# A change to a kernel

A Trainium2 kernel in Tile. Each change is traced through the code before it is run; then its result is given, and at the end why.

## The inputs

From the reference program:

~~~python
D_MODEL = 1024
BATCH = 1
SEQ = 1024
DEPTH = 2
N_MIXERS = 2
N_A = (DEPTH + 1) // 2
N_B = DEPTH // 2
N_META = 16
EXPAND = 2
E_CONV = EXPAND * D_MODEL
CONV_WIDTH = 3
E_MLSTM = EXPAND * D_MODEL
N_HEADS = 4
DV = E_MLSTM // N_HEADS
DK = DV // 2
QK = N_HEADS * DK
CHUNK = 64
RMS_EPS = 1e-6
kernel_name = "hybrid_shortconv_mlstm_interleaved"
_drawn_inputs = setup_inputs
def setup_inputs(seed: int = 0) -> dict:
    key = jax.random.key(seed)
    ks = jax.random.split(key, 12)
    f32 = jnp.float32
    x = jax.random.normal(ks[0], (BATCH, SEQ, D_MODEL), f32)
    meta_tokens = jax.random.normal(ks[1], (N_META, D_MODEL), f32)
    norm_w = 1.0 + 0.05 * jax.random.normal(ks[2], (DEPTH, D_MODEL), f32)
    conv_in_w = jax.random.normal(ks[3], (N_A, D_MODEL, 4 * E_CONV), f32) * D_MODEL ** -0.5
    conv_w = jax.random.normal(ks[4], (N_A, CONV_WIDTH, E_CONV), f32) * CONV_WIDTH ** -0.5
    conv_out_w = jax.random.normal(ks[5], (N_A, E_CONV, D_MODEL), f32) * E_CONV ** -0.5
    n_in = 2 * QK + 3 * E_MLSTM + 2 * N_HEADS
    mlstm_in_w = jax.random.normal(ks[6], (N_B, D_MODEL, n_in), f32) * D_MODEL ** -0.5
    i_bias = 0.1 * jax.random.normal(ks[7], (N_B, N_HEADS), f32)
    f_bias = jnp.linspace(3.0, 6.0, N_HEADS, dtype=f32)[None, :] + 0.1 * jax.random.normal(ks[8], (N_B, N_HEADS), f32)
    mlstm_gate_b = jnp.concatenate([i_bias, f_bias], axis=-1)
    mlstm_head_norm_w = 1.0 + 0.05 * jax.random.normal(ks[9], (N_B, E_MLSTM), f32)
    mlstm_out_w = jax.random.normal(ks[10], (N_B, E_MLSTM, D_MODEL), f32) * E_MLSTM ** -0.5
    final_norm_w = 1.0 + 0.05 * jax.random.normal(ks[11], (D_MODEL,), f32)
    return {"x": x, "meta_tokens": meta_tokens, "norm_w": norm_w, "conv_in_w": conv_in_w,
            "conv_w": conv_w, "conv_out_w": conv_out_w, "mlstm_in_w": mlstm_in_w,
            "mlstm_gate_b": mlstm_gate_b, "mlstm_head_norm_w": mlstm_head_norm_w,
            "mlstm_out_w": mlstm_out_w, "final_norm_w": final_norm_w}
def setup_inputs(seed=0):
    import zlib
    import numpy as np
    out = dict(_drawn_inputs(seed))
    spreads = {}
    factors = {'mlstm_head_norm_w': 4.128}
    for name, (base, spread) in spreads.items():
        noise = np.random.default_rng([zlib.crc32(name.encode()), seed]).standard_normal(out[name].shape)
        drawn = base * np.exp(spread * noise) if base else spread * noise
        out[name] = __import__('jax').numpy.asarray(drawn.astype(out[name].dtype))
    for name, factor in factors.items():
        out[name] = (out[name] * factor).astype(out[name].dtype)
    return out
~~~

## The kernel

This version passes the check below. Parts that the changes do not touch are left out, as marked.

~~~python
from contextlib import ExitStack
import concourse.bass as bass
import concourse.tile as tile
from concourse import bass_isa, mybir
from concourse._compat import with_exitstack
F32 = mybir.dt.float32
F16 = mybir.dt.float16
I32 = mybir.dt.int32
AF = mybir.ActivationFunctionType
ALU = mybir.AluOpType
AX = mybir.AxisListType
PSUM = bass.MemoryType.PSUM
DRAM = bass.MemoryType.DRAM
P = 128
D = 1024
KT = D // P
NMETA = 16
SEQ = 1024
TOK = NMETA + SEQ
TH = TOK // 2
NJ = 16
NG = 4
NH = 4
DV = 512
NC = 4
# ... lines 26 to 31 stand in the diff
UT = 7
QKV_SCALE = 2.0 ** -16
TINY = 2.0 ** -100
OPS = ("P1", "P2", "P6", "P5", "P7", "P3", "P4")
PASSES = ((0, 0), (0, 1), (1, 0))
def pair(t, *idx):
    return tuple(x[idx] for x in t)
@with_exitstack
def trunk(ctx, tc, hx, wci, wco, wqk, wv, woz, wg, wmo, cw, nw, gb, hnw, fnw, out):
    nc = tc.nc
    const = ctx.enter_context(tc.tile_pool(name="const", bufs=1))
    small = ctx.enter_context(tc.tile_pool(name="small", bufs=4))
    wraw = ctx.enter_context(tc.tile_pool(name="wraw", bufs=3))
    wsum = ctx.enter_context(tc.tile_pool(name="wsum", bufs=2))
    whl = ctx.enter_context(tc.tile_pool(name="whl", bufs=5))
    big = ctx.enter_context(tc.tile_pool(name="big", bufs=1))
    def exponent(mx, name):
        n = mx.shape[1]
        am = small.tile([P, n], F32, tag="am", name=f"am_{name}")
        nc.gpsimd.partition_all_reduce(am, mx, channels=P, reduce_op=bass_isa.ReduceOp.max)
        m1 = small.tile([P, 1], F32, tag="m1", name=f"m1_{name}")
        if n > 1:
            nc.vector.tensor_reduce(out=m1, in_=am, axis=AX.X, op=ALU.max)
            am = m1
        nc.vector.tensor_scalar(out=m1, in0=am, scalar1=TINY, scalar2=None, op0=ALU.max)
        e = small.tile([P, 1], I32, tag="e", name=f"e_{name}")
        nc.vector.tensor_scalar(out=e, in0=m1.bitcast(I32), scalar1=0x7F800000, scalar2=None, op0=ALU.bitwise_and)
        return e
    def block_scale(mx, t, name):
        e = exponent(mx, name)
        s = small.tile([P, 1], F32, tag="s", name=f"s_{name}", bufs=8)
        inv = small.tile([P, 1], F32, tag="inv", name=f"inv_{name}", bufs=8)
        nc.vector.tensor_scalar(out=s.bitcast(I32), in0=e, scalar1=-1.0, scalar2=float((254 + t) << 23), op0=ALU.mult, op1=ALU.add)
        nc.vector.tensor_scalar(out=inv.bitcast(I32), in0=e, scalar1=float(t << 23), scalar2=None, op0=ALU.subtract)
        return s, inv
    def times(a, b, name, tag="ds"):
        t = small.tile([P, 1], F32, tag=tag, name=name, bufs=8)
        nc.vector.tensor_scalar(out=t, in0=a, scalar1=b, scalar2=None, op0=ALU.mult)
        return t
    def absmax(out_, in_, axis=AX.X):
        nc.vector.tensor_reduce(out=out_, in_=in_, axis=axis, op=ALU.max, apply_absolute_value=True)
    def split(dst, raw, s, eng=None):
        hi, lo = dst
        if s is None:
            nc.scalar.copy(hi, raw)
            (eng or nc.vector).tensor_tensor(out=lo, in0=raw, in1=hi, op=ALU.subtract)
        else:
# ... lines 79 to 86 stand in the diff
            t = tuple(whl.tile([P, 2, 512], F16, tag=x, name=f"{x}{tag}_{self.name}") for x in ("whi", "wlo"))
            split(pair(t, slice(None), slice(0, n)), raw, self.s)
            for i, x in enumerate(names):
                self.ops[x] = pair(t, slice(None), i)
        def stages(self):
            name = self.name
            r1 = wraw.tile([P, 2, 512], F32, tag="raw", name=f"r1_{name}")
# ... lines 94 to 107 stand in the diff
            add(out=s34[:, 0, :], in0=r1[:, 0, :], in1=r2[:, 0, :], op=ALU.subtract)
            add(out=s34[:, 1, :], in0=r1[:, 1, :], in1=s21[:, 0, :], op=ALU.subtract)
            yield
            self.put(r1, ("P1", "P2"), "a")
            yield
            self.put(s21, ("P6", "P5"), "b")
            yield
            self.put(s34, ("P7", "P3"), "c")
            yield
            if self.a21:
                self.put(r2, ("A21", "P4"), "d")
            else:
                self.put(r2[:, 1:2, :], ("P4",), "d")
            yield
    class GateUnit:
        def __init__(self, src, name):
            self.src, self.name, self.left = src, name, 2
        def stages(self):
            raw = wraw.tile([P, 2, 512], F32, tag="raw", name=f"raw_{self.name}")[:, 0, :]
            nc.sync.dma_start(raw, self.src)
            mx = small.tile([P, 2], F32, tag="mx", name=f"mx_{self.name}")[:, 0:1]
            absmax(mx, raw)
            self.s, self.inv = block_scale(mx, WT, self.name)
            yield
            self.w = whl.tile([P, 2, 512], F16, tag="whi", name=f"whl_{self.name}").rearrange("p a (k c) -> p (a k) c", c=128)
            split((self.w[:, :, 0:64], self.w[:, :, 64:128]), raw.rearrange("p (k c) -> p k c", c=64), self.s)
            yield
    units = {}
    order = []
    def announce(key, unit):
        units[key] = unit
        order.append(unit)
    def all_stages():
        for u in order:
            for _ in u.stages():
                u.left -= 1
                yield
    prep = all_stages()
    def step():
        next(prep, None)
    def take(key):
        u = units.pop(key)
        while u.left:
            step()
        return u
    class Operands:
        def __init__(self, groups, spare=None, s=None):
            self.q = [list(q) + [None] for q, _ in groups]
            for q, t in zip(self.q, spare or [q[3] for q in self.q]):
                q[4] = t
            self.dst = [d for _, d in groups]
            self.s = s
        def hi(self, x, i, gs=None):
            for g in gs or range(len(self.q)):
# ... lines 162 to 164 left out
                else:
                    nc.scalar.activation(o, q, AF.Identity, scale=self.s)
# ... lines 167 to 170 left out
                    (eng or nc.vector).tensor_tensor(out=o, in0=q, in1=o_hi, op=ALU.subtract)
                else:
                    nc.vector.scalar_tensor_tensor(out=o, in0=q, scalar=self.s, in1=o_hi, op0=ALU.mult, op1=ALU.subtract)
        def put(self, x, i):
            for g in range(len(self.q)):
                self.hi(x, i, (g,))
                self.lo(x, i, (g,))
        def sub(self, o, a, b, eng, gs=None):
            for g in gs or range(len(self.q)):
                q = self.q[g]
                (eng or nc.vector).tensor_tensor(out=q[o], in0=q[a], in1=q[b], op=ALU.subtract)
        def t1(self, eng=None, gs=None):
            self.sub(0, 1, 0, eng, gs)
        def t2(self, eng=None):
            self.sub(4, 3, 0, eng)
        def t3(self, eng=None):
            self.sub(1, 3, 1, eng)
        def t4(self, eng=None):
            self.sub(2, 2, 4, eng)
    def moving_ops(groups, s):
        u = Operands(groups, None, s)
        u.put("P1", 0)
        u.put("P2", 2)
        u.t1()
        u.put("P3", 3)
        u.t3()
        u.t2()
        u.put("P6", 4)
        u.put("P5", 0)
        u.put("P7", 1)
        u.t4()
        u.put("P4", 2)
    def by_hand():
        e = mybir.EngineType
        return tc.manual_schedule(engines={e.Pool, e.DVE, e.Activation, e.SP})
    order_by_hand = ExitStack()
    def mm(o, lhs, rhs, start, stop):
        nc.tensor.matmul(o, lhs, rhs, start=start, stop=stop, skip_group_check=True)
    def feed(accs, w, u, nk, fresh):
        for kt in range(nk):
            for q, (a, b) in enumerate(PASSES):
# ... lines 212 to 218 stand in the diff
            for g in (2, 3) if j == NJ - 1 else (G,):
                for i in range(2):
                    announce(f"co{g}_{i}", Unit(wco[g, i], f"co{g}_{i}"))
    for hd in range(NH + 1):
        if hd == 0:
            announce("g", GateUnit(wg, "g"))
        if hd < NH:
            for which in (1, 0) if hd == 0 else (0, 1):
                announce(f"{'qk'[which]}{hd}", Unit(wqk[which, hd], f"{'qk'[which]}{hd}", which == 1))
        if hd > 0:
            for i in range(2):
                announce(f"mo{hd - 1}_{i}", Unit(wmo[hd - 1, i], f"mo{hd - 1}_{i}"))
        if hd < NH:
            for i in range(2):
                announce(f"v{hd}_{i}", Unit(wv[hd, i], f"v{hd}_{i}", True))
            for which in range(2):
                for i in range(2):
                    announce(f"{'oz'[which]}{hd}_{i}", Unit(woz[which, hd, i], f"{'oz'[which]}{hd}_{i}", layer=1))
    h = big.tile([P, KT, TOK], F32, name="h")
    nw_sb = const.tile([P, 2, KT], F32, name="nw_sb")
    nc.sync.dma_start(nw_sb, nw)
    for kt in range(KT):
        nc.sync.dma_start(h[:, kt, :TH], hx[:, kt, :TH])
    ones = const.tile([P, P], F32, name="ones")
    nc.vector.memset(ones, 1.0)
# ... lines 244 to 249 stand in the diff
    nc.vector.memset(eps, EPS)
    root = const.tile([P, 1], F32, name="root")
    nc.scalar.activation(root, eps, AF.Sqrt)
    nws, inv_u, s_u = [], [], []
    for i in range(2):
        mx = small.tile([P, 1], F32, tag="mx", name=f"mx_nw{i}")
        absmax(mx, nw_sb[:, i, :])
        s, inv = block_scale(mx, UT, f"nw{i}")
        sk = const.tile([P, 1], F32, name=f"s_u{i}")
        nc.vector.tensor_copy(sk, s)
        ik = const.tile([P, 1], F32, name=f"inv_u{i}")
        nc.vector.tensor_copy(ik, inv)
        w = const.tile([P, KT], F32, name=f"nws{i}")
        nc.vector.tensor_scalar(out=w, in0=nw_sb[:, i, :], scalar1=s, scalar2=None, op0=ALU.mult)
        nws.append(w)
        inv_u.append(ik)
        s_u.append(sk)
    class Rstd:
        def __init__(self, tmp, acc, n, blocks, name, sums=None):
            self.tmp, self.acc, self.n, self.blocks, self.name = tmp, acc, n, blocks, name
            self.sums = acc[:, 1024 - blocks :] if sums is None else sums[:, :blocks]
            self.opened = False
        def add(self, term, blocks, last):
            for i, b in enumerate(blocks):
                mm(self.sums[: self.n, b : b + 1], term[:, i * self.n : (i + 1) * self.n], ones[:, :1], not self.opened, last)
                self.opened = True
        def root(self):
            self.r = self.tmp.tile([P, self.blocks], F32, name=f"r_{self.name}")
            r = self.r[: self.n]
            nc.scalar.activation(r, self.sums[: self.n], AF.Sqrt, scale=1.0 / D, bias=eps[: self.n])
            nc.vector.reciprocal(r, r)
        def back(self, rs=None):
            n, w = self.n, self.n * self.blocks
            for b in range(self.blocks):
                row = self.r[:n, b : b + 1].broadcast_to([n, P])
                ends = [b * n] + [x for x in (512,) if b * n < x < (b + 1) * n] + [(b + 1) * n]
                for lo, hi in zip(ends, ends[1:]):
                    mm(self.acc[:, lo:hi], row, ident[:n, lo - b * n : hi - b * n], lo % 512 == 0, hi in (512, w))
            if rs is None:
                rs = self.tmp.tile([P, w], F32, name=f"rs_{self.name}")
            nc.scalar.copy(rs, self.acc[:, :w])
            return rs
    class Normed:
        def __init__(self, pool, i, cols, name, spare=None):
            self.i, self.cols = i, cols
            n = cols[0].stop - cols[0].start
            tiles = [pool.tile([P, 2, 2, 2, n], F32, name=f"u32_{name}_{r}") for r in range(2)]
            self.quarters = [[t[:, kh, :, nh, :] for kh in range(2) for nh in range(2)] for t in tiles]
            self.spare = spare or [pool.tile([P, 2, n], F32, name=f"spare_{name}_{r}") for r in range(2)]
        def tiles(self, x, gs):
            for r in gs:
                for k in range(2):
                    kt = 4 * (x // 2) + 2 * r + k
                    yield self.quarters[r][x][:, k], h[:, kt, self.cols[x % 2]], nws[self.i][:, kt : kt + 1]
        def gain(self, x, gs=(0, 1)):
            for q, hv, w in self.tiles(x, gs):
                nc.scalar.activation(q, hv, AF.Identity, scale=w)
        def scale(self, x, rs, gs=(0, 1), eng=None):
            for q, hv, w in self.tiles(x, gs):
                if eng:
                    eng.tensor_tensor(out=q, in0=q, in1=rs, op=ALU.mult)
                else:
                    nc.vector.scalar_tensor_tensor(out=q, in0=hv, scalar=w, in1=rs, op0=ALU.mult, op1=ALU.mult)
    class Squares:
        def __init__(self, pool, w, name, room=None):
            self.pool, self.w, self.name = pool, w, name
            self.room = pool.tile([P, 2, 2, w], F32, name=f"ssq_{name}") if room is None else room
            self.sums = [self.room[:, i] for i in range(2)]
            self.fresh = [True, True]
            self.late = [[], []]
            self.n = 0
        def add(self, hv, nh, eng):
            if self.fresh[nh]:
                nc.scalar.activation(self.sums[nh], hv, AF.Square)
                self.fresh[nh] = False
                return
            self.n += 1
            sq = self.pool.tile([P, 2, self.w], F32, tag="sq", name=f"sq_{self.name}_{self.n}", bufs=3)
            nc.scalar.activation(sq, hv, AF.Square)
            if eng is None:
                self.late[nh].append(sq)
            else:
                eng.tensor_tensor(out=self.sums[nh], in0=self.sums[nh], in1=sq, op=ALU.add)
        def total(self, rstd, halves=(0, 1)):
            blocks = rstd.blocks // 2
            for nh in halves:
                terms = [t[:, m] for t in [self.sums[nh]] + self.late[nh] for m in range(2)]
                for i, t in enumerate(terms):
                    rstd.add(t, range(nh * blocks, (nh + 1) * blocks), i == len(terms) - 1)
    def pool(stack, name, **kw):
        return stack.enter_context(tc.tile_pool(name=name, reuse_waits="tile", **{"bufs": 1, **kw}))
    nb_stack = ExitStack()
    with ExitStack() as l0:
        psum = pool(l0, "ps0", bufs=4, space=PSUM)
        ub_a = pool(l0, "ub0a", side="right")
        cpp = pool(l0, "cp0", bufs=4, side="right")
        t0 = ExitStack()
        ub_b = pool(t0, "ub0b")
        QW = TH // 2
        def v2(t):
            return t.rearrange("p (c n) -> p c n", c=2)
        def acc_tile(name):
            return psum.tile([P, 2, 512], F32, tag="acc", name=name)
        def flat(t):
            return t.rearrange("p c n -> p (c n)")
        def spans(acc):
            return [(acc[:, c, :QW], slice(c * QW, (c + 1) * QW)) for c in range(2)]
        def used(acc):
            return acc[:, :, :QW]
        uo0 = [tuple(p.tile([P, 7, 2, TH], F16, name=f"u0_{r}_{x}") for x in ("hi", "lo")) for r, p in enumerate((ub_a, ub_b))]
        cols = [slice(0, TH), slice(TH, TOK)]
        with ExitStack() as n0:
            nt = pool(n0, "nt0")
# ... lines 363 to 395 stand in the diff
            rstds[1].root()
            u32.scale(2, rs0, (0,))
            u.hi("P2", 2, (0,))
            u.lo("P2", 2, (0,))
            rs1 = rstds[1].back()
            u32.gain(3)
            u32.scale(3, rs1, eng=nc.gpsimd)
            u32.scale(1, rs1)
            u.t1()
            u.hi("P5", 0)
            u.t2()
            u.t3(nc.gpsimd)
            step()
            u.hi("P6", 4)
            u.lo("P6", 4)
            u.hi("P3", 3)
            u.lo("P5", 0)
            u.t4(nc.gpsimd)
            step()
            u.hi("P7", 1)
            u.lo("P7", 1)
            u.lo("P3", 3)
            step()
            u.hi("P4", 2)
            u.lo("P4", 2)
            order_by_hand.close()
        cw_sb = const.tile([P, NJ, 3], F32, name="cw_sb")
        nc.sync.dma_start(cw_sb, cw)
        gb_sb = const.tile([64, 1], F32, name="gb_sb")
        nc.sync.dma_start(gb_sb, gb)
        hnw_sb = const.tile([P, NJ], F32, name="hnw_sb")
        nc.sync.dma_start(hnw_sb, hnw)
        fnw_sb = const.tile([P, KT], F32, name="fnw_sb")
        nc.sync.dma_start(fnw_sb, fnw)
        tmp = pool(t0, "tmp0")
        gt = tuple(tmp.tile([P, 7, 2, TH], F16, name=f"g_{x}") for x in ("hi", "lo"))
        cx = tmp.tile([P, 2 + TOK], F32, name="cx")
        nc.vector.memset(cx[:, 0:2], 0.0)
        def copy_out(acc, ds, tag, name):
            t = cpp.tile([P, 528], F32, tag="cp", name=f"{tag}_{name}")[:, :TH]
            nc.scalar.activation(v2(t), used(acc), AF.Identity, scale=ds)
            return t
        def project(name, on11, on12, on21, on22):
# ... lines 439 to 441 left out
            step()
            step()
# ... lines 444 to 452 left out
            step()
# ... lines 454 to 457 left out
            step()
            run("P7", x, False)
            u3 = copy_out(x, ds, "u3", name)
            nc.gpsimd.tensor_tensor(out=u3, in0=u3, in1=p5, op=ALU.add)
# ... lines 462 to 464 left out
            step()
            run("P4", x, False)
            on21(x, ds)
        def axpy(dst, acc, ds, addend):
            nc.vector.scalar_tensor_tensor(out=v2(dst), in0=used(acc), scalar=ds, in1=v2(addend), op0=ALU.mult, op1=ALU.add)
        def conv_tile(j, g, between):
            xt = tmp.tile([P, 2, TH], F32, tag="xz", name=f"x_{j}")
            cxr = cx[:, 2:].rearrange("p (a n) -> p a n", a=2)
            c2 = []
            project(
                f"xc{j}",
# ... lines 476 to 485 left out
            nc.scalar.activation(y, cx[:, 2:], AF.Identity, scale=cw_sb[:, j, 2:3])
            for k in (1, 2):
                nc.vector.scalar_tensor_tensor(out=y, in0=cx[:, 2 - k : 2 - k + TOK], scalar=cw_sb[:, j, 2 - k : 3 - k], in1=y, op0=ALU.mult, op1=ALU.add)
            yh = y.rearrange("p (a n) -> p a n", a=2)
            zt = tmp.tile([P, 2, TH], F32, tag="xz", name=f"z_{j}")
# ... lines 491 to 504 left out
        class Lane:
            def __init__(self, ops, new, pieces, quarter):
                self.ops, self.new, self.pieces, self.quarter = ops, new, pieces, quarter
        def add_product(name, groups, inv_g, copies, hook=None):
            for un in range(2):
# ... lines 510 to 512 left out
                step()
                step()
                def run(op, lanes, accs, fresh):
                    for lane, acc in zip(lanes, accs):
                        for pieces in lane.pieces(acc):
                            for kt in range(2):
                                for q, (a, b) in enumerate(PASSES):
                                    for o, m, cols, opens in pieces:
                                        mm(
                                            o, ops[op][a][:, kt * 256 + m * P : kt * 256 + (m + 1) * P], lane.ops[op][b][:, kt, cols],
                                            fresh and opens and kt == 0 and q == 0, kt == 1 and q == 2,
                                        )
                def direct(lanes, accs, mh, nh):
                    for lane, acc in zip(lanes, accs):
                        hv = lane.quarter(un, mh, nh)
                        nc.vector.scalar_tensor_tensor(out=hv, in0=acc, scalar=ds, in1=hv, op0=ALU.mult, op1=ALU.add)
                def via_copy(lanes, accs, mh, nh, tag):
                    for i, (lane, acc) in enumerate(zip(lanes, accs)):
                        t = copies(acc, ds, f"{tag}_{name}_{un}_{i}")
                        hv = lane.quarter(un, mh, nh)
                        nc.gpsimd.tensor_tensor(out=hv, in0=hv, in1=t, op=ALU.add)
                for gi, lanes in enumerate(groups):
                    def tiles(t):
                        return [lane.new(f"{t}_{name}_{un}_{gi}_{i}") for i, lane in enumerate(lanes)]
                    def done(i, *quarters):
                        if hook:
                            hook(un, gi, i, [(nh, lane.quarter(un, mh, nh)) for mh, nh in quarters for lane in lanes])
                        elif i in (0, 1, 3):
                            step()
# ... lines 542 to 563 left out
        def whole_lane(ops, m):
            return Lane(
                ops, lambda name: used(acc_tile(name)),
                lambda acc: [[(acc[:, c], m, slice(c * QW, (c + 1) * QW), True) for c in range(2)]],
                lambda un, mh, nh: v2(h[:, mh * 4 + un * 2 + m, cols[nh]]),
# ... lines 569 to 576 left out
        def copy_two(acc, ds, name):
            n = acc.shape[2]
            t = cpp.tile([P, 528], F32, tag="cp", name=name)[:, : 2 * n].rearrange("p (a n) -> p a n", a=2)
            nc.scalar.activation(t, acc, AF.Identity, scale=ds)
# ... lines 581 to 604 left out
        for j in range(NJ):
            jj = j % 4
            if jj == 0:
                g_new = tmp.tile([P, 4, 2, TH], F32, tag="g32", name=f"g32_{j}")
                m_new = small.tile([P, 4], F32, tag="mxg", name=f"mxg_{j}", bufs=2)
# ... lines 610 to 625 left out
        um = ub.tile([P, KT, 48], F16, name="um")
# ... lines 627 to 629 left out
        nt = pool(l0, "nt1", side="right")
        sq = [Squares(nt, 264 - 8 * part, f"b{part}") for part in range(2)]
        u32 = Normed(nt, 1, halves, "b", [x.room.rearrange("p a b n -> p (a b n)")[:, : 2 * HALF].rearrange("p (a n) -> p a n", a=2) for x in sq])
        u = Operands(
            [(q, {x: pair(uo, slice(None), i, slice(2 * r, 2 * r + 2)) for i, x in enumerate(OPS)}) for r, q in enumerate(u32.quarters)],
            u32.spare,
        )
        rstds, rs = [None, None], [None, None]
        def totals(part, *nhs):
            if rstds[part] is None:
                rstds[part] = Rstd(nt, flat(acc_tile(f"psm{part}")), (88, 128)[part], (6, 4)[part], f"b{part}")
            sq[part].total(rstds[part], nhs)
        def back(part):
            rs[part] = rstds[part].back()
        def hook(un, part, i, quarters):
            late = (un, part, i) == (1, 1, 4)
            for nh, hv in quarters:
                sq[part].add(hv, nh, None if late else nc.vector if un else nc.gpsimd)
            if i == 0 and part == 0 or i in (1, 3) and part == 1 and un == 0:
                step()
            if (un, part, i) == (1, 0, 0):
                tc.keep_in_program_order(nc.scalar.activation(root, eps, AF.Sqrt))
            if (un, part, i) == (1, 1, 1):
                totals(0, 0, 1)
                rstds[0].root()
# ... lines 655 to 658 left out
        rs0 = rs[0][:, NMETA:]
        u32.gain(2)
        u32.scale(0, rs0)
        u32.scale(2, rs0, eng=nc.gpsimd)
# ... lines 663 to 665 left out
        rstds[1].root()
        u.lo("P2", 2)
        u32.gain(3)
        back(1)
        step()
        with by_hand():
            u32.scale(3, rs[1], eng=nc.gpsimd)
            u32.scale(1, rs[1])
# ... lines 674 to 678 left out
            step()
# ... lines 680 to 684 left out
            step()
# ... lines 686 to 688 left out
            step()
            u.hi("P4", 2)
            u.lo("P4", 2)
        m32 = nt.tile([P, KT, NMETA], F32, name="m32")
        nc.gpsimd.tensor_tensor(out=m32, in0=h[:, :, meta], in1=rs[0][:, None, meta].broadcast_to([P, KT, NMETA]), op=ALU.mult)
        nc.gpsimd.tensor_tensor(out=m32, in0=m32, in1=nws[1][:, :, None].broadcast_to([P, KT, NMETA]), op=ALU.mult)
        split((um[:, :, 0:NMETA], um[:, :, 32 : 32 + NMETA]), m32, None)
    psum = pool(l1, "ps1", bufs=4, space=PSUM)
    dram = l1.enter_context(tc.tile_pool(name="dram1", bufs=1, space=DRAM))
# ... lines 698 to 704 left out
    def w_tile(name):
        return tmp.tile([P, HALF], F32, tag="w", name=name, bufs=4)
    def project(name, sc, on11, on12, on21, on22, fresh_tile=w_tile, tokens_out=False, extra=None, during=None):
# ... lines 708 to 710 left out
        step()
        step()
# ... lines 713 to 723 left out
        def copy_out(acc, tag):
            t = fresh_tile(f"{tag}_{name}")
            nc.scalar.activation(t, acc, AF.Identity, scale=ds)
# ... lines 727 to 729 left out
        def axpy(acc, t):
            nc.vector.scalar_tensor_tensor(out=t, in0=acc, scalar=ds, in1=t, op0=ALU.mult, op1=ALU.add)
# ... lines 732 to 736 left out
        step()
# ... lines 738 to 743 left out
        step()
        run("P7", x, False)
        u3 = copy_out(x, "u3")
        nc.gpsimd.tensor_tensor(out=u3, in0=u3, in1=p5, op=ALU.add)
# ... lines 748 to 750 left out
        step()
# ... lines 752 to 776 left out
    def keep_acc(dst, acc):
        nc.scalar.activation(dst[0], acc, AF.Copy, scale=QKV_SCALE)
        nc.vector.scalar_tensor_tensor(out=dst[1], in0=acc, scalar=QKV_SCALE, in1=dst[0], op0=ALU.mult, op1=ALU.subtract)
    def plain(ops, mh, kt, sl=slice(0, P)):
# ... lines 781 to 783 left out
    def q_or_k(hd, which, ip=None):
# ... lines 785 to 802 left out
        def meta_k(ops):
            pm = s_tile(f"km{hd}")
            for mh in range(2):
                for kt in range(KT):
                    w = plain(ops, mh, kt)
                    first, last = mh == 0 and kt == 0, mh == 1 and kt == KT - 1
                    mm(pm[:, mh * 48 : (mh + 1) * 48], w[0], um[:, kt, :], first, False)
                    mm(pm[:, mh * 48 : mh * 48 + NMETA], w[1], um[:, kt, 0:NMETA], False, last)
            pm = pm[:, :96].rearrange("p (m n) -> p m n", m=2)
            k32 = small.tile([P, 2, NMETA], F32, tag="k32", name=f"k32_{hd}", bufs=2)
            nc.scalar.activation(k32, pm[:, :, 32:48], AF.Identity, scale=qkv)
            nc.vector.scalar_tensor_tensor(out=k32, in0=pm[:, :, 0:NMETA], scalar=qkv, in1=k32, op0=ALU.mult, op1=ALU.add)
# ... lines 815 to 824 left out
    def score_units(hd, s_q, s_k):
# ... lines 826 to 833 left out
        c = small.tile([P, 3], F32, tag="cqs", name=f"cqs{hd}", bufs=2)
        for i, top in enumerate((14 + 254, -11 + 254)):
            nc.vector.tensor_scalar(out=c[:, i : i + 1].bitcast(I32), in0=e[:, i : i + 1], scalar1=-1.0, scalar2=float(top << 23), op0=ALU.mult, op1=ALU.add)
        c_q, c_s, c_p = (c[:, i : i + 1] for i in range(3))
        nc.vector.tensor_tensor(out=c_p, in0=c_q, in1=c_s, op=ALU.mult)
        kq = small.tile([P, 1], F32, tag="kq", name=f"kq{hd}", bufs=2)
# ... lines 840 to 844 left out
    def rows3(t, src, cols, sc=None):
        hi, lo = t[0:NMETA, cols], t[64 : 64 + NMETA, cols]
        if sc is None:
            nc.scalar.copy(hi, src)
            nc.vector.tensor_tensor(out=lo, in0=src, in1=hi, op=ALU.subtract)
        else:
            nc.scalar.activation(hi, src, AF.Identity, scale=sc)
            nc.vector.scalar_tensor_tensor(out=lo, in0=src, scalar=sc, in1=hi, op0=ALU.mult, op1=ALU.subtract)
        nc.gpsimd.tensor_copy(t[32 : 32 + NMETA, cols], hi)
    def values(hd, at, during):
        v = tuple(at.tile([P, 8, DV], F16, name=f"v{x}_{hd}") for x in ("hi", "lo"))
        kv = small.tile([P, 2], F32, tag="kv", name=f"kv{hd}", bufs=2)
        for un in range(2):
# ... lines 858 to 861 left out
            def meta_v(ops):
                pm = s_tile(f"vm{hd}_{un}")[:48, : 2 * P]
                for mh in range(2):
                    for kt in range(KT):
                        w = plain(ops, mh, kt)
                        o = slice(mh * P, (mh + 1) * P)
                        first, last = mh == 0 and kt == 0, mh == 1 and kt == KT - 1
                        mm(pm[:, o], um[:, kt, :], w[0], first, False)
                        mm(pm[:NMETA, o], um[:, kt, 0:NMETA], w[1], False, last)
                v32 = w_tile(f"v32_{hd}_{un}")[:NMETA, : 2 * P]
                nc.scalar.activation(v32, pm[32:48], AF.Identity, scale=qkv[32:48])
                nc.vector.scalar_tensor_tensor(out=v32, in0=pm[:NMETA], scalar=qkv[:NMETA], in1=v32, op0=ALU.mult, op1=ALU.add)
                cols = slice(2 * un * P, 2 * (un + 1) * P)
                nc.scalar.copy(v_m[0:NMETA, cols], v32)
                nc.vector.tensor_tensor(out=v_m[32 : 32 + NMETA, cols], in0=v32, in1=v_m[0:NMETA, cols], op=ALU.subtract)
                nc.gpsimd.tensor_copy(v_m[64 : 64 + NMETA, cols], v_m[0:NMETA, cols])
# ... lines 878 to 889 left out
        km = small.tile([P, 1], F32, tag="km", name=f"km{hd}", bufs=2)
        nc.vector.tensor_tensor(out=km, in0=kv[:, 0:1], in1=kv[:, 1:2], op=ALU.min)
        fix = small.tile([P, 2], F32, tag="fix", name=f"fix{hd}", bufs=2)
# ... lines 893 to 895 left out
    class Attention:
        def __init__(self, hd, at, ac, units):
            self.hd, self.at, self.ac = hd, at, ac
            self.c_q, self.c_s, self.c_p, self.kq = units
            self.er, self.acc, self.p, self.qdc, self.kw, self.st = {}, {}, {}, {}, {}, {}
            self.num = [None] * NC
            self.s32 = n32[1][:, 0:2, :]
            self.nsum = at.tile([P, 2], F32, name=f"nsum{hd}")
        def weighted_keys(self):
# ... lines 905 to 909 left out
            for c in range(NC - 1):
# ... lines 911 to 915 left out
                for b in range(2):
                    w, src = wcol[:, 2 * c + b, hd : hd + 1], ps[:, b * 256 : (b + 1) * 256]
                    nc.scalar.activation(t[0][:, b], src, AF.Identity, scale=w)
                    nc.vector.scalar_tensor_tensor(out=t[1][:, b], in0=src, scalar=w, in1=t[0][:, b], op0=ALU.mult, op1=ALU.subtract)
# ... lines 920 to 923 left out
        def decayed_queries(self, c):
            t = tuple(self.at.tile([P, 2, CHUNK], F16, tag=f"qd{x}", name=f"qd{x}{self.hd}_{c}", bufs=2) for x in ("hi", "lo"))
            split(t, qd[:, :, (c - 1) * CHUNK : c * CHUNK], self.c_q)
            self.qdc[c] = t
        def weights(self, c):
# ... lines 929 to 943 left out
            nc.scalar.activation(p32[:, 0:CHUNK], er, AF.Exp, scale=-1.0, bias=acol[:, 2 * c, hd : hd + 1])
            nc.scalar.activation(p32[:, CHUNK:], er[:, P:], AF.Exp, scale=-1.0, bias=acol[:, 2 * c + 1, hd : hd + 1])
# ... lines 946 to 948 left out
            p = tuple(at.tile([P, CHUNK + P], F16, tag=f"p{x}", name=f"p{x}{hd}_{c}", bufs=3) for x in ("hi", "lo"))
# ... lines 950 to 952 left out
            nc.gpsimd.tensor_tensor(out=p32[:, P:CHUNK], in0=p32[:, P:CHUNK], in1=p32[:, CHUNK:], op=ALU.add)
            if c == 0:
# ... lines 955 to 957 left out
                nc.scalar.activation(m32, er[:NMETA], AF.Exp, scale=-1.0, bias=acol[:NMETA, 8, hd : hd + 1])
                nc.vector.scalar_tensor_tensor(out=m32, in0=ps[:NMETA, :CHUNK], scalar=self.c_p[:NMETA], in1=m32, op0=ALU.mult, op1=ALU.mult)
                rows3(p_m, m32, slice(None))
                nc.gpsimd.tensor_tensor(out=p32[:NMETA, :CHUNK], in0=p32[:NMETA, :CHUNK], in1=m32, op=ALU.add)
        def state(self, v, c):
# ... lines 963 to 980 left out
            t = tuple(at.tile([P, 2, DV], F16, tag=f"st{x}", name=f"st{x}{hd}_{c}", bufs=2) for x in ("hi", "lo"))
            for i in range(2):
                s32 = self.s32[:, i]
                if c > 0:
                    nc.vector.scalar_tensor_tensor(out=s32, in0=s32, scalar=decay[:, hd, c - 1 : c], in1=ps[i], op0=ALU.mult, op1=ALU.add)
# ... lines 986 to 991 left out
            if c > 0:
                nc.vector.scalar_tensor_tensor(out=nsum, in0=nsum, scalar=decay[:, hd, c - 1 : c], in1=pn, op0=ALU.mult, op1=ALU.add)
            else:
                nc.vector.tensor_copy(nsum, pn)
            nk = at.tile([P, 2], F32, tag="nk", name=f"nk{hd}_{c}", bufs=2)
            nc.vector.tensor_scalar(out=nk, in0=nsum, scalar1=self.c_p, scalar2=None, op0=ALU.mult)
            for i in range(2):
                acc = self.acc[c + 1]
                nc.vector.scalar_tensor_tensor(out=acc, in0=qd[:, i, c * CHUNK : (c + 1) * CHUNK], scalar=nk[:, i : i + 1], in1=acc, op0=ALU.mult, op1=ALU.add)
# ... lines 1001 to 1043 left out
        def norms(self, half, km):
            hd, n = self.hd, n32[half]
            pd = s_tile(f"pd{hd}_{half}")
            for c in range(2):
                mm(pd[:, c * CHUNK : (c + 1) * CHUNK], ones, self.acc[2 * half + c], c == 0, c == 1)
            ssv = w_tile(f"ssv{hd}_{half}")
            for vt in range(4):
                sq = ssv if vt == 0 else w_tile(f"sqn{hd}_{half}_{vt}")
                nc.scalar.activation(sq, n[:, vt, :], AF.Square)
                if vt > 0:
                    nc.gpsimd.tensor_tensor(out=ssv, in0=ssv, in1=sq, op=ALU.add)
            pss = s_tile(f"pss{hd}_{half}")
            nc.tensor.matmul(pss, ones, ssv, start=True, stop=True)
            em = w_tile(f"em{hd}_{half}")
            nc.sync.dma_start(em, m_d[hd : hd + 1, halves[half]].partition_broadcast(P))
            nc.scalar.activation(em, em, AF.Exp, scale=-1.0)
# ... lines 1060 to 1062 left out
            nc.scalar.activation(den, den, AF.Square, scale=km)
            nc.vector.scalar_tensor_tensor(out=den, in0=den, scalar=DV * EPS, in1=pss, op0=ALU.mult, op1=ALU.add)
            nc.vector.tensor_scalar(out=den, in0=den, scalar1=2.0 ** -106, scalar2=2.0 ** 117, op0=ALU.max, op1=ALU.min)
            nc.scalar.activation(den, den, AF.Sqrt, scale=1.0 / DV)
# ... lines 1067 to 1069 left out
    def gates_of(hd, zt, mxh, during):
        for which in range(2):
            for un in range(2):
# ... lines 1073 to 1088 left out
                def done_acc(acc, ds):
                    t = zt(f"f_{name}")
                    nc.scalar.activation(t, acc, fn, scale=ds)
# ... lines 1092 to 1104 left out
    def input_and_forget_gates(tmp):
# ... lines 1106 to 1118 left out
        gate_terms(pgm[:, :NMETA], [(k, (um[:, k, 0:NMETA], um[:, k, 32 : 32 + NMETA])) for k in range(KT)])
        gate = tmp.tile([NH, 2, TOK], F32, name="gate")
        rest = tmp.tile([NH, 2, TOK], F32, name="rest")
        for i in (1, 0):
            for c in range(3):
                to, src = ((halves[c], pg[c]) if c < 2 else (meta, pgm[:, :NMETA]))
                rows, low = slice(32 * i, 32 * i + NH), slice(64 + 32 * i, 64 + 32 * i + NH)
                nc.scalar.activation(gate[:, i, to], src[rows], AF.Identity, scale=dsg[rows], bias=gb_sb[rows])
                nc.vector.tensor_scalar(out=rest[:, i, to], in0=src[low], scalar1=dsg[low], scalar2=None, op0=ALU.mult)
            nc.gpsimd.tensor_tensor(out=gate[:, i], in0=gate[:, i], in1=rest[:, i], op=ALU.add)
# ... lines 1129 to 1132 left out
        nc.scalar.activation(ga, ga, AF.Exp, scale=-1.0)
# ... lines 1134 to 1139 left out
        nc.vector.tensor_tensor_scan(out=m, data0=logf, data1=logi, initial=0.0, op0=ALU.add, op1=ALU.max)
# ... lines 1141 to 1143 left out
        for s in seg:
            nc.vector.tensor_tensor_scan(out=b[:, s], data0=logf[:, s], data1=zero[:, : s.stop - s.start], initial=0.0, op0=ALU.add, op1=ALU.add)
# ... lines 1146 to 1150 left out
        for s in seg[1:]:
            nc.scalar.activation(i_row[:, s], e_row[:, s], AF.Exp, scale=-1.0, bias=m[:, s.start - 1 : s.start])
# ... lines 1153 to 1180 left out
    def copies(acc, ds, name):
# ... lines 1182 to 1184 left out
        nc.scalar.activation(t, acc, AF.Identity, scale=ds)
# ... lines 1186 to 1197 left out
    for hd in range(NH):
        with ExitStack() as st:
# ... lines 1200 to 1209 left out
            zp = pool(st, f"zp{hd}", bufs=8)
            mxh = small.tile([P, 8], F32, tag="mxh", name=f"mxh{hd}", bufs=2)
            gates_of(hd, lambda name: zp.tile([P, HALF], F32, tag="z", name=name), mxh, lambda: att.norms(1, km))
        with ExitStack() as st:
# ... lines 1214 to 1225 left out
            else:
# ... lines 1227 to 1232 left out
                sq = [Squares(fq, 256, "f0", qd[:, :, :HALF].rearrange("p a (m n) -> p a m n", m=2)), Squares(fq, 256, "f1")]
                nc.scalar.activation(root, eps, AF.Sqrt)
                sums = s_tile("psf")
                rstds = [Rstd(fq, s_tile(f"rf{p}"), 128, 4, f"f{p}", sums[:, 16 * p :]) for p in range(2)]
                def total(p):
                    sq[p].total(rstds[p])
                    rstds[p].root()
                def normed(p):
                    rf = rstds[p].back(w_tile(f"rs_f{p}"))
                    for kt in range(KT):
                        o = h[:, kt, halves[p]]
                        w = fnw_sb[:, kt : kt + 1]
                        if kt % 3 == 2:
                            nc.scalar.activation(o, o, AF.Identity, scale=w)
# ... lines 1247 to 1250 left out
                def hook(un, part, i, quarters):
                    for nh, hv in quarters:
                        sq[part].add(hv, nh, nc.vector if un else nc.gpsimd)
                    if i == 0 and part == 0 or i in (1, 3) and part == 1:
                        step()
                    if (un, part) == (1, 1):
                        if i == 1:
                            total(0)
# ... lines 1259 to 1261 left out
    total(1)
    normed(1)
def _layout(x, meta_tokens, norm_w, conv_in_w, conv_w, conv_out_w, mlstm_in_w, mlstm_gate_b, mlstm_head_norm_w, mlstm_out_w, final_norm_w):
# ... lines 1265 to 1267 left out
    hx = hx.T.reshape(KT, P, TOK).transpose(1, 0, 2)
# ... lines 1269 to 1271 left out
    wci = np.stack([unit(wc[:, :, :, s, j]) for j in range(NJ) for s in ([2, 1], [3, 0])])
# ... lines 1273 to 1286 left out
    wg = np.concatenate([g[:, :4], z, g[:, 4:], z], axis=1).reshape(KT, P, 64).transpose(1, 0, 2).reshape(P, KT * 64)
    cw = np.asarray(conv_w)[0].reshape(3, NJ, P).transpose(2, 1, 0)
    nw = np.asarray(norm_w).reshape(2, KT, P).transpose(2, 0, 1)
# ... lines 1290 to 1293 left out
    fnw = np.asarray(final_norm_w).reshape(KT, P).T
    return dict(hx=hx, wci=wci, wco=wco, wqk=wqk, wv=wv, woz=woz, wg=wg, wmo=wmo, cw=cw, nw=nw, gb=gb, hnw=hnw, fnw=fnw)
_INS = ["hx", "wci", "wco", "wqk", "wv", "woz", "wg", "wmo", "cw", "nw", "gb", "hnw", "fnw"]
def kernel(**inputs):
# ... lines 1298 to 1307 left out
    out = nc.dram_tensor("out_dram", (P, KT, SEQ), F32, kind="ExternalOutput").ap()
# ... lines 1309 to 1313 left out
~~~

## The check

Each version is built for the chip and then run in the instruction-level simulator with its race detector on. The run must end, and the outputs must be finite and agree with the reference within bounds. A version can fail by a data race, a semaphore race, a deadlock, NaN or inf, wrong values, a read of memory that it has not written, or a refusal by the build. The simulator fills memory that was never written with NaN and refuses most reads of bytes that still belong to an earlier tile. Tile gives a tile its slot at its first write; tiles of one tag take their slots in the order in which the code first writes them, while other ready work may be reordered; a deadlock over slots is found when the kernel is built.

## Change 1, to the kernel above

~~~diff
--- before.py
+++ after.py
@@ -26,6 +26,7 @@
 CHUNK = SEQ // NC
 EPS = 1e-6
 HALF = 512
+RISE = 18
 SPLIT0 = ((slice(0, 264), slice(264, 528)), (slice(528, 784), slice(784, 1040)))
 SPLIT1 = tuple(tuple(slice(NMETA + p * 512 + i * 256, NMETA + p * 512 + (i + 1) * 256) for i in range(2)) for p in range(2))
 WT = 12
@@ -79,8 +80,8 @@
             nc.scalar.activation(hi, raw, AF.Identity, scale=s)
             nc.vector.scalar_tensor_tensor(out=lo, in0=raw, scalar=s, in1=hi, op0=ALU.mult, op1=ALU.subtract)
     class Unit:
-        def __init__(self, src, name, a21=False, layer=None):
-            self.src, self.name, self.a21, self.layer, self.left = src, name, a21, layer, 5
+        def __init__(self, src, name, a21=False, layer=None, first=False):
+            self.src, self.name, self.a21, self.layer, self.first, self.left = src, name, a21, layer, first, 8 if first else 5
             self.ops = {}
         def put(self, raw, names, tag):
             n = raw.shape[1]
@@ -94,14 +95,20 @@
             nc.sync.dma_start(r1, self.src[:, 0:2])
             r2 = wraw.tile([P, 2, 512], F32, tag="raw", name=f"r2_{name}")
             nc.sync.dma_start(r2, self.src[:, 2:4])
+            if self.first:
+                yield
             mx = small.tile([P, 2], F32, tag="mx", name=f"mx_{name}")
             absmax(mx[:, 0:1], r1.rearrange("p a b -> p (a b)"))
             absmax(mx[:, 1:2], r2.rearrange("p a b -> p (a b)"))
+            if self.first:
+                yield
             self.s, self.inv = block_scale(mx, WT, name)
             if self.layer is not None:
                 self.ds = times(self.inv, inv_u[self.layer], f"ds_{name}")
             s21 = wsum.tile([P, 2, 512], F32, tag="sum", name=f"s21_{name}")
             s34 = wsum.tile([P, 2, 512], F32, tag="sum", name=f"s34_{name}")
+            if self.first:
+                yield
             add = nc.gpsimd.tensor_tensor
             add(out=s21[:, 1, :], in0=r2[:, 0, :], in1=r2[:, 1, :], op=ALU.add)
             add(out=s21[:, 0, :], in0=s21[:, 1, :], in1=r1[:, 0, :], op=ALU.subtract)
@@ -212,7 +219,7 @@
                 for acc, cols in accs:
                     mm(acc, w(kt)[a], u(kt, cols)[b], fresh and kt == 0 and q == 0, kt == nk - 1 and q == 2)
     for j in range(NJ):
-        announce(f"xc{j}", Unit(wci[2 * j], f"xc{j}", layer=0))
+        announce(f"xc{j}", Unit(wci[2 * j], f"xc{j}", layer=0, first=j == 0))
         announce(f"zb{j}", Unit(wci[2 * j + 1], f"zb{j}", layer=0))
         G = j // 4 - 1
         if j % 4 == 0 and j > 0 and G < 2 or j == NJ - 1:
@@ -244,6 +251,10 @@
     ident = const.tile([P, P], F32, name="ident")
     nc.vector.memset(ident, 1.0)
     nc.gpsimd.affine_select(out=ident, in_=ident, pattern=[[-1, P]], compare_op=ALU.is_equal, fill=0.0, base=0, channel_multiplier=1)
+    with tc.tile_pool(name="rise", bufs=1, space=PSUM) as p:
+        rise = p.tile([P, P], F32, name="rise")
+        for _ in range(RISE):
+            nc.tensor.matmul(rise, ones, ones, start=True, stop=True)
     ident16 = const.tile([P, P], F16, name="ident16")
     nc.gpsimd.tensor_copy(ident16, ident)
     eps = const.tile([P, 1], F32, name="eps")
@@ -363,33 +374,45 @@
             u32 = Normed(nt, 0, cols, "a")
             u = Operands([(q, {x: pair(uo0[r], slice(None), i) for i, x in enumerate(OPS)}) for r, q in enumerate(u32.quarters)], u32.spare)
             rstds = [Rstd(nt, flat(acc_tile(f"psn{nh}")), TH // 5, 5, f"a{nh}") for nh in range(2)]
-            def squares(nh, kts, pairs):
+            held = {}
+            def squares(nh, kts):
                 for kt in kts:
-                    sq = nt.tile([P, TH], F32, tag="sq", name=f"sq_a{nh}_{kt}", bufs=6)
-                    nc.scalar.activation(sq, h[:, kt, cols[nh]], AF.Square)
-                    if pairs:
-                        if kt % 2 == 0:
-                            even = sq
-                            continue
-                        nc.vector.tensor_tensor(out=sq, in0=even, in1=sq, op=ALU.add)
-                    rstds[nh].add(sq, range(5), kt == KT - 1)
+                    held[nh, kt] = nt.tile([P, TH], F32, tag="sq", name=f"sq_a{nh}_{kt}", bufs=6)
+                    nc.scalar.activation(held[nh, kt], h[:, kt, cols[nh]], AF.Square)
+            def plus(nh, a, b):
+                nc.vector.tensor_tensor(out=held[nh, b], in0=held[nh, a], in1=held[nh, b], op=ALU.add)
+            def total(nh, kts):
+                for kt in kts:
+                    rstds[nh].add(held[nh, kt], range(5), kt == KT - 1)
             order_by_hand.enter_context(by_hand())
-            squares(0, range(KT), True)
+            for kt in range(0, KT, 2):
+                squares(0, (kt, kt + 1))
+                plus(0, kt, kt + 1)
+                if kt == 2:
+                    plus(0, 1, 3)
+                if kt > 0:
+                    total(0, (kt + 1,))
             step()
             for kt in range(KT):
                 nc.sync.dma_start(h[:, kt, TH:], hx[:, kt, TH:])
             rstds[0].root()
-            squares(1, (0, 1), False)
+            squares(1, (0, 1))
+            step()
             rs0 = rstds[0].back()
-            squares(1, (2, 3), False)
-            u32.scale(0, rs0, (0, 1))
+            u32.scale(0, rs0, (0,))
+            squares(1, (2, 3))
+            total(1, range(4))
             u32.gain(2, (1,))
             u32.scale(2, rs0, (1,), nc.gpsimd)
-            step()
+            u32.scale(0, rs0, (1,))
             u.hi("P1", 0, (0,))
-            squares(1, (4, 5), False)
+            step()
+            squares(1, (4, 5))
+            step()
+            step()
             u.hi("P1", 0, (1,))
-            squares(1, (6, 7), False)
+            squares(1, (6, 7))
+            total(1, range(4, 8))
             u.lo("P1", 0)
             u.hi("P2", 2, (1,))
             u.lo("P2", 2, (1,), nc.gpsimd)
~~~

### Trace

1. The diff, hunk by hunk.
- Hunk 1 adds `RISE = 18`.
- Hunk 2 gives `Unit` a flag `first`, with `left` 8 instead of 5.
- Hunk 3 adds three `yield`s in `stages`; tags "raw", "mx", "sum", "s", "inv", "ds".
- Hunk 4 sets `first` for unit `xc0` only.
- Hunk 5 adds PSUM pool "rise", a [128,128] fp32 tile, and 18 matmuls of `ones` by `ones`.
- Hunk 6 splits `squares` into `squares`, `plus`, `total`; tag "sq" (bufs=6), `rstds[0/1].sums`, moved `u32.scale`, and `step()` calls going from 2 to 5, all inside `by_hand()`.

2. Stage count. The old `stages` has yields after `s34`, after puts "a", "b", "c" and after "d": 5, equal to the old `left`. With `first`, three more give 8, equal to the new `left`. `take` steps until `left` is 0, so `xc0` is complete when taken.

3. Step alignment. The generator moves as follows.
- First `step()`: DMAs of r1 and r2.
- Second: `absmax`.
- Third: `block_scale` and `ds`.
- Fourth: the gpsimd sums.
- Fifth: put "a".

The old two steps ended at the same point, the sums and then put "a". The three steps after line 395 issue puts "b", "c", "d" as before, so every later step lands on the stage it had.

`times(self.inv, inv_u[self.layer])` reads `inv_u[0]`, which is filled in the `for i in range(2)` loop well before the first step. `s21` and `s34` are created before a yield and first written after it, s21 first, with two slots in `wsum`.

4. The "rise" pool. `ones` is written by `nc.vector.memset(ones, 1.0)` just above. The output is 128 fp32 columns, 512 bytes, inside one 2 KiB bank. Both operands are fp32 in SBUF, the same kind as in `nc.tensor.matmul(pss, ones, ssv, start=True, stop=True)`. Each matmul has `start=True, stop=True`, so it is a closed group that overwrites, and every value is 128.

The Trainium skill, "TensorE: Matmul & The Clock Gate", states that matmuls start and end in program order. All 18 use the full array, so no row tiles are involved.

5. Does "rise" starve or collide with `ps0`? `ps0` has 4 slots of [P,2,512] fp32, that is 4 KiB or 2 banks each, 8 banks in all. The `with` block of "rise" closes before `psum = pool(l0, "ps0", ...)` opens, so the total never exceeds 8 banks. One `acc` tile reuses the bank of `rise`, and its first write follows the release of `rise`, which depends on the 18 matmuls.

Leftover written-bits: `Rstd.add` opens with `not self.opened`, that is start=True. The Trainium skill, "PSUM — Partial Sum Buffer", states that such a matmul clears the bits of the whole bank over the quadrants it writes. The sums sit at columns 1019..1023 (second bank) on `TH // 5` = 104 partitions, so all four quadrants are cleared. Blocks 1..4 then find clear bits and overwrite. `back` starts with `lo % 512 == 0`, so each bank is opened afresh. Nothing reads the 128s.

6. Half 0 by hand.
- kt=0: sq0, sq1; `plus(0,0,1)` gives held1 = s0+s1; no total.
- kt=2: held3 = s2+s3; `plus(0,1,3)` gives held3 = s0+s1+s2+s3; total(3), with start=True on block 0 and `last` False.
- kt=4: held5 = s4+s5; total(5).
- kt=6: held7 = s6+s7; total(7), where `kt == KT - 1` gives `last`.

Each of the eight squares is counted once. Five blocks of 104 cover TH = 520. `plus` is fp32 SBUF on the vector engine with both inputs starting at partition 0.

7. Half 1. `squares(1, ...)` covers (0,1), (2,3), (4,5), (6,7). `total(1, range(4))` and `total(1, range(4, 8))` add each square once, with start at kt=0 and stop at kt=7. `rstds[1].root()` comes after the second total. The squares read `h[:, kt, TH:]`, whose DMAs stand before `squares(1, (0, 1))`. `psn0` and `psn1` are different `acc` tiles, so `rstds[0].back()` clears no bit of the half-1 group.

8. Do six "sq" slots suffice under the fixed order of `by_hand()`? There are sixteen tiles, written as A0..A7, B0..B7.
- A0..A5 take the six slots.
- A0 is released by `plus(0,0,1)`; A2 and A1 by the two pluses at kt=2. A6 and A7 therefore get slots from vector work that precedes them.
- A4 and A6 are released by their pluses; A3, A5 and A7 by the matmuls of `total(0, ...)`, which depend only on those pluses.
- B0..B3 are held until `total(1, range(4))`: four slots, all freed by half-0 readers earlier in the program.
- B4 and B5 bring the count to six. B6 and B7 need two of B0..B3, released by `total(1, range(4))`, which stands earlier and waits only on B0..B3.
- B4..B7 are held until the last total: four live.

Every slot wait points at an instruction earlier in the code, also under strict rotation (B0 after A2, B1 after A3, B6 after B0), so no cycle forms.

9. Neighbours on the tensor queue. PE is not in the manual set. `back` of half 0 needs `rstds[0].r`, from the scalar Sqrt and the vector reciprocal, both of which stand above B0 in the code. The scalar copy `rs0` waits on those matmuls and precedes B2 and B3. If PE placed the matmuls on B0 and B1 ahead of `back`, these are already satisfiable. A matmul on B2 ahead of `back` would block, but B2 follows the `rs0` copy on the scalar engine, so the scheduler cannot see it ready first.

10. Quarters of `u32`. `u32.scale(0, rs0, (0,))` writes quarter 0 of group 0 and `u32.scale(0, rs0, (1,))` writes that of group 1. Both come before `u.hi("P1", 0, (0,))`, `u.hi("P1", 0, (1,))` and `u.lo("P1", 0)`. `u32.gain(2, (1,))` precedes the gpsimd `scale(2, rs0, (1,))`, which precedes `u.hi("P2", 2, (1,))`. Quarter 2 of group 0 is written by `u32.scale(2, rs0, (0,))` before its read. The body of `hi` is partly left out (lines 162 to 164) and is unchanged.

11. Neighbours on gpsimd and the small tags. The gpsimd order is now `scale(2)`, `partition_all_reduce` (third step), the sums (fourth step), then `u.lo("P2", ..., nc.gpsimd)`. The all-reduce waits on `absmax` from the second step. The vector ops of `block_scale` wait on the all-reduce and follow it in the code. `mx` (4 slots) has two earlier users, both finished, and `mx_xc0` now lives across one yield. r1 and r2 take two of three "raw" slots; the next unit starts only after put "d". The r1/r2 DMAs keep their place on the sync queue, ahead of the second-half loads of `h`.

12. Weighing. The sums are the same terms in a slightly different fp32 order. Slots, banks and stage counts all close. The riskiest new access is the first `acc` write into the bank that `rise` used. It is closed by the `with tc.tile_pool(name="rise", ...)` block ending before `ps0` opens, and by the start flags `not self.opened` and `lo % 512 == 0`. Next in risk is the longer hold on "sq", closed by `total(1, range(4))` standing before `squares(1, (6, 7))`. The forecast is a pass.

Verdict before the run: it passes the check (chance of passing: 85 in 100).

### Result

The version passed the check.

## Why change 1 passed

A near version read memory that it had not written, or went out of bounds:

~~~text
RuntimeError: Attempt to read data for sbuf tensor h_73 (id: 6) accessed memory that's uninitialized
~~~

From that version to this one:

~~~diff
--- before.py
+++ after.py
@@ -82,5 +82,5 @@
     class Unit:
         def __init__(self, src, name, a21=False, layer=None, first=False):
-            self.src, self.name, self.a21, self.layer, self.first, self.left = src, name, a21, layer, first, 7 if first else 5
+            self.src, self.name, self.a21, self.layer, self.first, self.left = src, name, a21, layer, first, 8 if first else 5
             self.ops = {}
         def put(self, raw, names, tag):
@@ -96,4 +96,6 @@
             r2 = wraw.tile([P, 2, 512], F32, tag="raw", name=f"r2_{name}")
             nc.sync.dma_start(r2, self.src[:, 2:4])
+            if self.first:
+                yield
             mx = small.tile([P, 2], F32, tag="mx", name=f"mx_{name}")
             absmax(mx[:, 0:1], r1.rearrange("p a b -> p (a b)"))
@@ -391,9 +393,10 @@
                 if kt > 0:
                     total(0, (kt + 1,))
+            step()
+            for kt in range(KT):
+                nc.sync.dma_start(h[:, kt, TH:], hx[:, kt, TH:])
             rstds[0].root()
             squares(1, (0, 1))
             step()
-            for kt in range(KT):
-                nc.sync.dma_start(h[:, kt, TH:], hx[:, kt, TH:])
             rs0 = rstds[0].back()
             u32.scale(0, rs0, (0,))
~~~

The most fragile spot is where `for kt in range(KT): nc.sync.dma_start(h[:, kt, TH:], hx[:, kt, TH:])` stands among the reordered lines. Before this block only `h[:, kt, :TH]` is loaded. `squares(1, (0, 1))` reads `h[:, kt, cols[nh]]` with `cols[1] = slice(TH, TOK)`, columns 520 to 1039. Tile draws its dependencies from the access history of a tile in the order the code is traced, so a read waits only for a write that stands above it. In this version the eight loads stand above `rstds[0].root()` and `squares(1, (0, 1))`, so each Square waits for its load.

The near version had that loop below `squares(1, (0, 1))` and the following `step()`. The Squares for kt 0 and 1 then had no earlier writer of those columns. The message reports a read of uninitialized memory in sbuf tensor `h_73`; it names the tensor, not the instruction. In the printed code of the near version these two `nc.scalar.activation(..., AF.Square)` are the only reads of `h` that stand above their load, and the other differing lines (the added `yield` and `step()`, and `left` 8 for 7) only restage the weight unit `xc0` and do not touch `h`. The rule comes from the code order and the message. On a chip that version would likely square stale bytes into `rstds[1]` (not run); the simulator pass says nothing about the chip.

The trace in hindsight. The forecast was right. Step 7 decided it: the second-half loads "stand before `squares(1, (0, 1))`". Step 12 did not rank this access, naming the "rise" bank and the "sq" slots instead. Step 9's claim about what the scheduler "cannot see" ready, and step 5's wait on the release of `rise` by `ps0`, rested on assumed builder behaviour; step 10 rested partly on left-out lines of `hi`, as it said. The result settles, for the build and the simulator, that six "sq" slots give no deadlock and that the "rise" bank is reused without a reported race.

To carry over. When reads and loads are reordered in a Tile kernel where one tile is loaded in parts, check for each moved read that the DMA for exactly those columns still stands above it in the code.
